# A change to a kernel

A Trainium2 kernel in Tile for eight cores. Each change is traced through the code before it is run; then its result is given, and at the end why.

## The inputs

From the reference program:

~~~python
D_MODEL = 1024
BATCH = 1
SEQ = 256
DEPTH = 2
N_MIXERS = 2
N_CONV_LAYERS = (DEPTH + 1) // 2
N_ATTN_LAYERS = DEPTH // 2
D_FF = 2816
CONV_WIDTH = 31
N_HEADS = 16
HEAD_DIM = D_MODEL // N_HEADS
D_ATTN = N_HEADS * HEAD_DIM
BLOCK_Q = 128
RMS_EPS = 1e-6
LN_EPS = 1e-5
kernel_name = "macaron_conv_stickbreaking_hybrid"
_first_inputs = setup_float32
_narrow_inputs = setup_float32
_drawn_inputs = setup_float32
def setup_float32(seed: int = 0) -> dict:
    key = jax.random.key(0)
    ks = jax.random.split(key, 16)
    f32 = jnp.float32
    nrm = lambda k, shape, scale: jax.random.normal(k, shape, f32) * scale
    return {
        "x": jax.random.normal(ks[0], (BATCH, SEQ, D_MODEL), f32),
        "norm_g": 1.0 + nrm(ks[1], (DEPTH, 3, D_MODEL), 0.01),
        "final_g": 1.0 + nrm(ks[2], (D_MODEL,), 0.01),
        "ffn_w_in": nrm(ks[3], (DEPTH, 2, D_MODEL, 2 * D_FF), D_MODEL ** -0.5),
        "ffn_w_out": nrm(ks[4], (DEPTH, 2, D_FF, D_MODEL), D_FF ** -0.5),
        "conv_w_pw1": nrm(ks[5], (N_CONV_LAYERS, D_MODEL, 2 * D_MODEL), D_MODEL ** -0.5),
        "conv_b_pw1": nrm(ks[6], (N_CONV_LAYERS, 2 * D_MODEL), 0.01),
        "conv_w_dw": nrm(ks[7], (N_CONV_LAYERS, CONV_WIDTH, D_MODEL), CONV_WIDTH ** -0.5),
        "conv_b_dw": nrm(ks[8], (N_CONV_LAYERS, D_MODEL), 0.01),
        "conv_ln_g": 1.0 + nrm(ks[9], (N_CONV_LAYERS, D_MODEL), 0.01),
        "conv_ln_b": nrm(ks[10], (N_CONV_LAYERS, D_MODEL), 0.01),
        "conv_w_pw2": nrm(ks[11], (N_CONV_LAYERS, D_MODEL, D_MODEL), D_MODEL ** -0.5),
        "conv_b_pw2": nrm(ks[12], (N_CONV_LAYERS, D_MODEL), 0.01),
        "attn_w_qkv": nrm(ks[13], (N_ATTN_LAYERS, D_MODEL, 3 * D_ATTN), D_MODEL ** -0.5),
        "attn_w_o": nrm(ks[14], (N_ATTN_LAYERS, D_ATTN, D_MODEL), D_ATTN ** -0.5),
    }
def setup_float32(seed=0):
    import zlib
    import numpy as np
    out = dict(_first_inputs(seed))
    spreads = {}
    factors = {'norm_g': 4.982,
     'final_g': 31.096,
     'conv_b_pw1': 8.0,
     'conv_b_dw': 14.248,
     'conv_ln_g': 38.644,
     'conv_ln_b': 40.73,
     'conv_b_pw2': 28.108}
    for name, (base, spread) in spreads.items():
        noise = np.random.default_rng([zlib.crc32(name.encode()), seed]).standard_normal(out[name].shape)
        drawn = base * np.exp(spread * noise) if base else spread * noise
        out[name] = __import__('jax').numpy.asarray(drawn.astype(out[name].dtype))
    for name, factor in factors.items():
        out[name] = (out[name] * factor).astype(out[name].dtype)
    return out
def setup_float32(seed=0):
    out = dict(_narrow_inputs(seed))
    wider = {'final_g': 6.31, 'conv_ln_g': 5.26, 'conv_ln_b': 5.12, 'conv_b_pw2': 5.22}
    for name, times in wider.items():
        mean = out[name].mean()
        out[name] = (mean + times * (out[name] - mean)).astype(out[name].dtype)
    return out
def setup_float32(seed=0):
    import zlib
    import numpy as np
    out = dict(_drawn_inputs(seed))
    spreads = {}
    factors = {}
    for name, (base, spread) in spreads.items():
        noise = np.random.default_rng([zlib.crc32(name.encode()), seed]).standard_normal(out[name].shape)
        drawn = base * np.exp(spread * noise) if base else spread * noise
        out[name] = __import__('jax').numpy.asarray(drawn.astype(out[name].dtype))
    for name, factor in factors.items():
        out[name] = (out[name] * factor).astype(out[name].dtype)
    return out
def setup_inputs():
    return {k: jnp.asarray(v).astype(jnp.bfloat16) for k, v in setup_float32(0).items()}
~~~

## The kernel

This version passes the check below.

~~~python
from concourse import bass, mybir
from concourse.masks import make_identity
BF = mybir.dt.bfloat16
F32 = mybir.dt.float32
ALU = mybir.AluOpType
ACT = mybir.ActivationFunctionType
AX = mybir.AxisListType
ALL = ("core_a", "core_b", "hbm")
KW = 31
N = 128
AG = "R p f -> S p R f"
A2A = "R p S f -> S p R f"
def input_shard_spec():
    return {
        "x": (None, None, ALL),
        "norm_g": (None, None, ALL),
        "final_g": (ALL,),
        "ffn_w_out": (None, None, ALL, None),
        "conv_w_dw": (None, None, ALL),
        "conv_b_dw": (None, ALL),
        "conv_ln_g": (None, ALL),
        "conv_ln_b": (None, ALL),
        "conv_b_pw2": (None, ALL),
        "conv_w_pw2": (None, None, ALL),
        "attn_w_o": (None, None, ALL),
    }
def kernel(tc, ins, outs):
    nc = tc.nc
    out = outs[0]
    V, S, PE, G = nc.vector, nc.scalar, nc.tensor, nc.gpsimd
    with (
        tc.sbuf_pool(name="w", bufs=1) as wp,
        tc.sbuf_pool(name="sb", bufs=1) as sb,
        tc.psum_pool(name="ps", bufs=1) as pp,
    ):
        cnt = [0]
        def T(pool, shape, dt, name, bufs=None, tag=None):
            cnt[0] += 1
            kw = dict(tag=tag or name, bufs=bufs) if bufs else {}
            return pool.tile(shape, dt, name=f"{name}_{cnt[0]}", **kw)
        xt = T(sb, [128, 2, 128], BF, "xt")
        nc.sync.dma_start(out=xt[:], in_=ins["x"][0].rearrange("(b p) d -> p b d", p=128))
        rowsg = T(sb, [6, 128], BF, "rowsg")
        S.dma_start(out=rowsg[:], in_=ins["norm_g"].rearrange("i j d -> (i j) d"))
        pid = nc.sync.partition_id()
        rows = T(sb, [64, 128], BF, "rows")
        fgr = T(sb, [1, 128], BF, "fgr")
        S.dma_start(out=rows[6:37, :], in_=ins["conv_w_dw"][0])
        S.dma_start(out=rows[0:1, :], in_=ins["conv_b_dw"][:, :])
        S.dma_start(out=rows[1:2, :], in_=ins["conv_ln_g"][:, :])
        S.dma_start(out=rows[2:3, :], in_=ins["conv_ln_b"][:, :])
        S.dma_start(out=rows[3:4, :], in_=ins["conv_b_pw2"][:, :])
        S.dma_start(out=fgr[:], in_=ins["final_g"].rearrange("(o d) -> o d", o=1))
        chunks = []
        def load(dst, src):
            chunks.append((dst, src))
        def plan_ffn(i, f):
            wi = T(wp, [128, 2, 8, 352], BF, f"wi{i}{f}")
            src = ins["ffn_w_in"][i, f].rearrange("(c p) (g n) -> p c g n", p=128, g=2)
            for gu in range(2):
                load(wi[:, gu], src[:, :, gu, bass.ds(pid * 352, 352)])
            wo = T(wp, [128, 3, 1024], BF, f"wo{i}{f}")
            v = ins["ffn_w_out"][i, f]
            load(wo[:, 0:2, :], v[0:256, :].rearrange("(j p) d -> p j d", p=128))
            load(wo[:96, 2, :], v[256:352, :])
            return wi, wo
        def plan_cols(t, src, ng):
            src = src.rearrange("(c p) (g n) -> p c g n", p=128, g=ng)
            for gu in range(ng):
                load(t[:, :, gu, :], src[:, :, gu, bass.ds(pid * 128, 128)])
        W = {}
        W[0, 0] = plan_ffn(0, 0)
        pw1 = T(wp, [128, 8, 2, 128], BF, "pw1")
        plan_cols(pw1, ins["conv_w_pw1"][0], 2)
        pw2 = T(wp, [128, 8, 128], BF, "pw2")
        load(pw2[:], ins["conv_w_pw2"][0].rearrange("(c p) n -> p c n", p=128))
        W[0, 1] = plan_ffn(0, 1)
        W[1, 0] = plan_ffn(1, 0)
        qkv = T(wp, [128, 8, 3, 128], BF, "qkv")
        plan_cols(qkv, ins["attn_w_qkv"][0], 3)
        wao = T(wp, [128, 8, 128], BF, "wao")
        load(wao[:], ins["attn_w_o"][0].rearrange("(c p) n -> p c n", p=128))
        W[1, 1] = plan_ffn(1, 1)
        def release(trigger=None, k=1):
            for _ in range(k):
                if not chunks:
                    return
                dst, src = chunks.pop(0)
                d = nc.sync.dma_start(out=dst, in_=src)
                if trigger is not None:
                    tc.add_manual_dep(
                        d.ins, trigger.ins.name,
                        mybir.DependencyInfo(mybir.DependencyClass.Sync, mybir.DependencyReason.DATA),
                        reason="load behind exchange",
                    )
        release(k=4)
        nc.sync.dma_start(
            out=rows[4:6, :],
            in_=ins["conv_b_pw1"].rearrange("o (g n) -> (o g) n", g=2)[:, bass.ds(pid * 128, 128)],
        )
        identb = T(sb, [128, 128], BF, "identb")
        identf = T(sb, [128, 128], F32, "identf")
        make_identity(nc, identb[:])
        make_identity(nc, identf[:])
        onesb = T(sb, [128, 1], BF, "onesb")
        onesf = T(sb, [128, 1], F32, "onesf")
        onesr = T(sb, [1, 128], BF, "onesr")
        ones128 = T(sb, [128, 128], F32, "ones128")
        nhalf = T(sb, [128, 1], F32, "nhalf")
        V.memset(onesb[:], 1.0)
        V.memset(onesf[:], 1.0)
        V.memset(onesr[:], 1.0)
        V.memset(ones128[:], 1.0)
        V.memset(nhalf[:], -0.5)
        maskb = T(sb, [128, 128], BF, "maskb")
        V.memset(maskb[:], 0.0)
        G.affine_select(out=maskb[:], in_=maskb[:], pattern=[[-1, 128]], compare_op=ALU.is_gt,
                        fill=-1e30, base=0, channel_multiplier=1)
        scan1 = T(sb, [128, 257], F32, "scan1")
        V.memset(scan1[:], 0.0)
        V.memset(scan1[:, 256:257], 1.0)
        upad = T(sb, [128, KW - 1 + 256], BF, "upad")
        V.memset(upad[:, 0:KW - 1], 0.0)
        kT = T(sb, [128, 2, 256], BF, "kT")
        V.memset(kT[:], 0.0)
        vt = T(sb, [128, 2, 2, 128], BF, "vt")
        V.memset(vt[:], 0.0)
        diag = T(sb, [128, KW, 128], BF, "diag")
        def psA(shape, dt=F32):
            return T(pp, shape, dt, "A", bufs=3)
        def psO(shape, dt=F32):
            return T(pp, shape, dt, "O", bufs=2)
        def psM(shape, dt=F32):
            return T(pp, shape, dt, "m", bufs=3)
        pg = psM([128, 6], BF)
        PE.transpose(pg[:], rowsg[:], identb[0:6, 0:6])
        g32 = T(sb, [128, 6], F32, "g32")
        V.tensor_scalar(out=g32[:], in0=pg[:], scalar1=32.0, scalar2=None, op0=ALU.mult)
        g16 = T(sb, [128, 6], F32, "g16")
        V.tensor_scalar(out=g16[:], in0=pg[:], scalar1=16.0, scalar2=None, op0=ALU.mult)
        prm = T(sb, [128, 37], F32, "prm")
        bgh = T(sb, [128, 1], F32, "bgh")
        fg = T(sb, [128, 128], F32, "fg")
        b_dw, ln_g, ln_b, b_pw2, b_v = (prm[:, k:k + 1] for k in range(5))
        def params():
            pt = psM([128, 37], BF)
            PE.transpose(pt[:], rows[0:37, :], identb[0:37, 0:37])
            V.tensor_copy(out=prm[:], in_=pt[:])
            V.tensor_scalar(out=bgh[:], in0=prm[:, 5:6], scalar1=0.5, scalar2=None, op0=ALU.mult)
            for k in range(KW):
                V.tensor_scalar(out=diag[:, k, :], in0=identb[:], scalar1=prm[:, 6 + k:7 + k], scalar2=None, op0=ALU.mult)
            fgp = psM([128, 128])
            PE.matmul(fgp[:], onesr[:], fgr[:], start=True, stop=True)
            V.tensor_copy(out=fg[:], in_=fgp[:])
        rec = {}
        for s in range(2):
            for k in range(6):
                rec["x", k, s] = T(sb, [128, 8, N], BF, "XG")
                rec["s", k, s] = T(sb, [128, 8, 1], F32, "ST")
            for k in (0, 2, 3, 5):
                rec["p", k, s] = T(sb, [128, 8, N], BF, "P2")
            rec["ln", s] = T(sb, [128, 8, 2], F32, "LN")
            rec["cv", s] = T(sb, [128, 8, N], BF, "CV")
            rec["at", s] = T(sb, [128, 8, N], BF, "AT")
            rec["f", s] = T(sb, [128, 8, 65], F32, "FN")
        with tc.collective(replica_groups=[list(range(8))], shared_outs=[r[:] for r in rec.values()], sems=len(rec)) as cc:
            free = list(cc.sems)
            def send(key, src, a2a=False, loads=0):
                dst = rec[key][:]
                sem = free.pop()
                kw = {"rearrange": A2A} if a2a else {"repeat": AG}
                inc = cc.remote_dma_broadcast_einops(dst, src, remote_sem=sem, **kw)
                trig = cc.last_trigger
                cc.wait_inc(sem, inc, acquire=[dst])
                if loads:
                    release(trig, loads)
            def colsum(key, eps):
                t = T(sb, [128, 1], F32, "rt", bufs=4)
                V.tensor_reduce(out=t[:], in_=rec[key][:, :, 0], axis=AX.X, op=ALU.add)
                if eps:
                    V.tensor_scalar(out=t[:], in0=t[:], scalar1=eps[0], scalar2=eps[1], op0=ALU.mult, op1=ALU.add)
                o = T(sb, [128, 1], F32, "rc", bufs=4)
                G.tensor_tensor(out=o[:], in0=t[:], in1=nhalf[:], op=ALU.pow)
                return o
            def bcast(p, col):
                dg = T(sb, [128, 128], F32, "dg", bufs=4)
                V.tensor_scalar(out=dg[:], in0=identf[:], scalar1=col[:, 0:1], scalar2=None, op0=ALU.mult)
                PE.matmul(p, ones128[:], dg[:], start=True, stop=True)
            def stream(s):
                t0 = s * N
                sl = slice(t0, t0 + N)
                resid = T(sb, [128, N], F32, "resid")
                def sbt(name, dt=F32, bufs=4, shape=(128, N)):
                    return T(sb, list(shape), dt, name, bufs=bufs)
                def send_x(k, xg):
                    send(("x", k, s), xg[:], loads=1)
                    sq = sbt("sq", BF)
                    S.activation(sq[:], resid[:], ACT.Square)
                    p = psM([128, 1])
                    PE.matmul(p[:], sq[:], onesb[:], start=True, stop=True)
                    st = sbt("st", shape=(128, 1))
                    V.tensor_scalar(out=st[:], in0=p[:], scalar1=1024e-6 / 8, scalar2=None, op0=ALU.add)
                    send(("s", k, s), st[:])
                def rstd(k, row=True):
                    rc = colsum(("s", k, s), None)
                    if not row:
                        return rc
                    p = psM([128, N])
                    bcast(p[:], rc)
                    R = sbt("R")
                    S.activation(R[:], p[:], ACT.Copy)
                    return R, rc
                def ffn(k, w):
                    X = rec["x", k, s]
                    wi, wo = w
                    last = k == 5
                    ps = []
                    us = []
                    R = rc = None
                    for j in range(3):
                        m = 128 if j < 2 else 96
                        p = psA([128, 2, N])
                        for gu in range(2):
                            for c in range(8):
                                PE.matmul(p[:m, gu, :], wi[:, gu, c, 128 * j:128 * j + m], X[:, c, :], start=c == 0, stop=c == 7)
                        if R is None:
                            R, rc = rstd(k)
                        t = sbt("t")
                        V.tensor_tensor(out=t[:m], in0=p[:m, 0, :], in1=R[:m], op=ALU.mult)
                        g = sbt("s")
                        S.activation(g[:m], t[:m], ACT.Silu)
                        u = sbt("u", BF, bufs=6)
                        V.tensor_tensor(out=u[:m], in0=p[:m, 1, :], in1=g[:m], op=ALU.mult)
                        us.append(u)
                    ob = sbt("ob", BF, bufs=2, shape=(128, 8, N))
                    for hh in range(2):
                        p = psO([128, 4, N])
                        for q in range(4):
                            r = 4 * hh + q
                            for j in range(3):
                                m = 128 if j < 2 else 96
                                PE.matmul(p[:, q, :], wo[:m, j, 128 * r:128 * r + 128], us[j][:m], start=j == 0, stop=j == 2)
                        if hh == 0:
                            S.activation(ob[:, 0:4, :], p[:], ACT.Copy)
                        else:
                            V.tensor_copy(out=ob[:, 4:8, :], in_=p[:])
                    send(("p", k, s), ob[:], a2a=True, loads=1)
                    if last:
                        return rc
                    rg = sbt("rg")
                    V.tensor_scalar(out=rg[:], in0=resid[:], scalar1=g32[:, k + 1:k + 2], scalar2=None, op0=ALU.mult)
                    return R, rg
                def ffn_end(k, R, rg):
                    Pr = rec["p", k, s]
                    p = psM([128, N])
                    for r in range(8):
                        PE.matmul(p[:], identb[:], Pr[:, r, :], start=r == 0, stop=r == 7)
                    t1 = sbt("t1")
                    V.tensor_tensor(out=t1[:], in0=p[:], in1=R[:], op=ALU.mult)
                    xg = sbt("xg", BF)
                    V.scalar_tensor_tensor(out=xg[:], in0=t1[:], scalar=g16[:, k + 1:k + 2], in1=rg[:], op0=ALU.mult, op1=ALU.add)
                    V.scalar_tensor_tensor(out=resid[:], in0=t1[:], scalar=0.5, in1=resid[:], op0=ALU.mult, op1=ALU.add)
                    send_x(k + 1, xg)
                p = psM([128, 128], BF)
                PE.transpose(p[:], xt[:, s, :], identb[:])
                xg = sbt("xg", BF)
                V.tensor_scalar(out=xg[:], in0=p[:], scalar1=g32[:, 0:1], scalar2=None, op0=ALU.mult)
                S.activation(resid[:], p[:], ACT.Copy)
                send_x(0, xg)
                if s == 1:
                    params()
                yield
                R, rg = ffn(0, W[0, 0])
                yield
                ffn_end(0, R, rg)
                yield
                X = rec["x", 1, s]
                p = psA([128, 2, N])
                for gu in (1, 0):
                    for c in range(8):
                        PE.matmul(p[:, gu, :], pw1[:, c, gu, :], X[:, c, :], start=c == 0, stop=c == 7)
                R, _ = rstd(1)
                tg = sbt("t")
                V.tensor_tensor(out=tg[:], in0=p[:, 1, :], in1=R[:], op=ALU.mult)
                th = sbt("s")
                S.activation(th[:], tg[:], ACT.Tanh, bias=bgh[:], scale=0.5)
                tv = sbt("t")
                V.tensor_tensor(out=tv[:], in0=p[:, 0, :], in1=R[:], op=ALU.mult)
                sg = sbt("t")
                V.tensor_scalar(out=sg[:], in0=th[:], scalar1=0.5, scalar2=0.5, op0=ALU.mult, op1=ALU.add)
                V.scalar_tensor_tensor(out=upad[:, KW - 1 + t0:KW - 1 + t0 + N], in0=tv[:], scalar=b_v, in1=sg[:],
                                       op0=ALU.add, op1=ALU.mult)
                pc = psA([128, N])
                for k in range(KW):
                    PE.matmul(pc[:], diag[:, k, :], upad[:, t0 + k:t0 + k + N], start=k == 0, stop=k == KW - 1)
                uc = sbt("uc", bufs=2)
                S.activation(uc[:], pc[:], ACT.Identity, bias=b_dw)
                uq = sbt("uq", bufs=2)
                S.activation(uq[:], pc[:], ACT.Square, bias=b_dw)
                p = psM([128, 2])
                PE.matmul(p[:, 0:1], uc[:], onesf[:], start=True, stop=True)
                PE.matmul(p[:, 1:2], uq[:], onesf[:], start=True, stop=True)
                st = sbt("st2", shape=(128, 2))
                V.tensor_copy(out=st[:], in_=p[:])
                send(("ln", s), st[:])
                yield
                L = rec["ln", s]
                me = sbt("me", shape=(128, 2))
                V.tensor_reduce(out=me[:], in_=L[:].rearrange("p r a -> p a r"), axis=AX.X, op=ALU.add)
                V.tensor_scalar(out=me[:], in0=me[:], scalar1=1.0 / 1024, scalar2=None, op0=ALU.mult)
                var = sbt("var", shape=(128, 1))
                V.tensor_tensor(out=var[:], in0=me[:, 0:1], in1=me[:, 0:1], op=ALU.mult)
                V.tensor_tensor(out=var[:], in0=me[:, 1:2], in1=var[:], op=ALU.subtract)
                V.tensor_scalar(out=var[:], in0=var[:], scalar1=0.0, scalar2=1e-5, op0=ALU.max, op1=ALU.add)
                rl = sbt("rc", shape=(128, 1))
                G.tensor_tensor(out=rl[:], in0=var[:], in1=nhalf[:], op=ALU.pow)
                pm = psA([128, 2, N])
                bcast(pm[:, 1, :], me)
                bcast(pm[:, 0, :], rl)
                y = sbt("t")
                V.tensor_tensor(out=y[:], in0=uc[:], in1=pm[:, 1, :], op=ALU.subtract)
                y2 = sbt("t")
                V.tensor_tensor(out=y2[:], in0=y[:], in1=pm[:, 0, :], op=ALU.mult)
                v = sbt("u", BF, bufs=6)
                S.activation(v[:], y2[:], ACT.Silu, bias=ln_b, scale=ln_g)
                send(("cv", s), v[:], loads=1)
                rb = sbt("rg")
                V.tensor_scalar(out=rb[:], in0=resid[:], scalar1=b_pw2, scalar2=None, op0=ALU.add)
                yield
                p = psM([128, N])
                for c in range(8):
                    PE.matmul(p[:], pw2[:, c, :], rec["cv", s][:, c, :], start=c == 0, stop=c == 7)
                V.tensor_tensor(out=resid[:], in0=p[:], in1=rb[:], op=ALU.add)
                xg = sbt("xg", BF)
                V.tensor_scalar(out=xg[:], in0=resid[:], scalar1=g32[:, 2:3], scalar2=None, op0=ALU.mult)
                send_x(2, xg)
                yield
                R, rg = ffn(2, W[0, 1])
                yield
                ffn_end(2, R, rg)
                yield
                R, rg = ffn(3, W[1, 0])
                yield
                ffn_end(3, R, rg)
                yield
                X = rec["x", 4, s]
                p = psA([128, 2, N])
                for gu in (0, 1):
                    for c in range(8):
                        PE.matmul(p[:, gu, :], qkv[:, c, gu, :], X[:, c, :], start=c == 0, stop=c == 7)
                pv = psA([128, 128])
                for c in range(8):
                    PE.matmul(pv[:], X[:, c, :], qkv[:, c, 2, :], start=c == 0, stop=c == 7)
                R, rc = rstd(4)
                qT = sbt("qT", BF, bufs=2)
                V.tensor_tensor(out=qT[:], in0=p[:, 0, :], in1=R[:], op=ALU.mult)
                for h in range(2):
                    hs = slice(64 * h, 64 * h + 64)
                    V.tensor_tensor(out=kT[hs, h, sl], in0=p[hs, 1, :], in1=R[hs, :], op=ALU.mult)
                for h in range(2):
                    hs = slice(64 * h, 64 * h + 64)
                    S.activation(vt[:, s, h, hs], pv[:, hs], ACT.Copy, scale=rc[:, 0:1])
                kb = s + 1
                nk = 128 * kb
                pz = psA([128, 2, 256])
                for h in range(2):
                    if s:
                        PE.matmul(pz[:, h, 0:128], qT[:], kT[:, h, 0:128], start=True, stop=True)
                    PE.matmul(pz[:, h, nk - 128:nk], identb[:], maskb[:], start=True, stop=False)
                    PE.matmul(pz[:, h, nk - 128:nk], qT[:], kT[:, h, nk - 128:nk], start=False, stop=True)
                om = sbt("om", bufs=2, shape=(128, 2, 257))
                V.memset(om[:, :, nk:nk + 1], 0.0)
                P = sbt("P", bufs=2, shape=(128, 2, 257))
                a = sbt("a", BF, bufs=2, shape=(128, 2, 256))
                po = psM([128, N])
                for h in range(2):
                    S.activation(om[:, h, 0:nk], pz[:, h, 0:nk], ACT.Tanh, scale=0.0625)
                    V.tensor_scalar(out=om[:, h, 0:nk], in0=om[:, h, 0:nk], scalar1=-0.5, scalar2=0.5, op0=ALU.mult, op1=ALU.add)
                    V.tensor_tensor_scan(out=P[:, h, 0:nk + 1][:, ::-1], data0=om[:, h, 0:nk + 1][:, ::-1],
                                         data1=scan1[:, 256 - nk:257][:, ::-1], initial=0.0, op0=ALU.mult, op1=ALU.add)
                    V.tensor_tensor(out=a[:, h, 0:nk], in0=P[:, h, 1:nk + 1], in1=P[:, h, 0:nk], op=ALU.subtract)
                    pa = psA([128, 2, 128], BF)
                    for q in range(kb):
                        PE.transpose(pa[:, q, :], a[:, h, 128 * q:128 * q + 128], identb[:])
                    aT = sbt("aT", BF, bufs=2, shape=(128, 2, 128))
                    S.activation(aT[:, 0:kb, :], pa[:, 0:kb, :], ACT.Copy)
                    for q in range(kb):
                        PE.matmul(po[:], vt[:, q, h, :], aT[:, q, :], start=h == 0 and q == 0, stop=h == 1 and q == kb - 1)
                oT = sbt("oT", BF, bufs=2)
                V.tensor_copy(out=oT[:], in_=po[:])
                send(("at", s), oT[:], loads=1)
                yield
                p = psM([128, N])
                for c in range(8):
                    PE.matmul(p[:], wao[:, c, :], rec["at", s][:, c, :], start=c == 0, stop=c == 7)
                V.tensor_tensor(out=resid[:], in0=p[:], in1=resid[:], op=ALU.add)
                xg = sbt("xg", BF)
                V.tensor_scalar(out=xg[:], in0=resid[:], scalar1=g32[:, 5:6], scalar2=None, op0=ALU.mult)
                send_x(5, xg)
                yield
                rc = ffn(5, W[1, 1])
                residT = sbt("residT", bufs=2)
                p = psM([128, 128])
                PE.transpose(p[:], resid[:], identf[:])
                S.activation(residT[:], p[:], ACT.Copy)
                rh = sbt("rh", bufs=2, shape=(128, 1))
                V.tensor_scalar(out=rh[:], in0=rc[:], scalar1=0.5, scalar2=None, op0=ALU.mult)
                yield
                Pr = rec["p", 5, s]
                p = psM([128, 128])
                for r in range(8):
                    PE.matmul(p[:], Pr[:, r, :], identb[:], start=r == 0, stop=r == 7)
                xf = sbt("xf", bufs=2)
                V.scalar_tensor_tensor(out=xf[:], in0=p[:], scalar=rh[:], in1=residT[:], op0=ALU.mult, op1=ALU.add)
                pay = sbt("pay", bufs=2, shape=(128, 65))
                sq = sbt("sqf", bufs=2)
                S.activation(sq[:], xf[:], ACT.Square, accum_out=pay[:, 64:65])
                V.tensor_tensor(out=pay[:, 0:64].bitcast(BF), in0=xf[:], in1=fg[:], op=ALU.mult)
                send(("f", s), pay[:])
                yield
                F = rec["f", s]
                ss = sbt("rt", shape=(128, 1))
                V.tensor_reduce(out=ss[:], in_=F[:, :, 64], axis=AX.X, op=ALU.add)
                V.tensor_scalar(out=ss[:], in0=ss[:], scalar1=1.0 / 1024, scalar2=1e-6, op0=ALU.mult, op1=ALU.add)
                rf = sbt("rc", shape=(128, 1))
                G.tensor_tensor(out=rf[:], in0=ss[:], in1=nhalf[:], op=ALU.pow)
                o = sbt("o", BF, bufs=2, shape=(128, 8, 128))
                V.tensor_scalar(out=o[:], in0=F[:, :, 0:64].bitcast(BF), scalar1=rf[:], scalar2=None, op0=ALU.mult)
                nc.sync.dma_start(out=out[0, sl, :], in_=o[:].rearrange("p r d -> p (r d)"))
            gens = [stream(0), stream(1)]
            while gens:
                for g in list(gens):
                    try:
                        next(g)
                    except StopIteration:
                        gens.remove(g)
            assert not chunks
~~~

## The check

Each version is built for the chip and then run in the instruction-level simulator with its race detector on. The run must end, and the outputs must be finite and agree with the reference within bounds. A version can fail by a data race, a semaphore race, a deadlock, NaN or inf, wrong values, a read of memory that it has not written, or a refusal by the build. The simulator fills memory that was never written with NaN and refuses most reads of bytes that still belong to an earlier tile. Tile gives a tile its slot at its first write; tiles of one tag take their slots in the order in which the code first writes them, while other ready work may be reordered; a deadlock over slots is found when the kernel is built.

## Change 1, to the kernel above

~~~diff
--- before.py
+++ after.py
@@ -43,6 +43,9 @@
         rowsg = T(sb, [6, 128], BF, "rowsg")
         S.dma_start(out=rowsg[:], in_=ins["norm_g"].rearrange("i j d -> (i j) d"))
         pid = nc.sync.partition_id()
+        warm = T(sb, [128, 1], F32, "warm")
+        V.memset(warm[:], 0.0)
+        S.activation(warm[:], warm[:], ACT.Silu)
         rows = T(sb, [64, 128], BF, "rows")
         fgr = T(sb, [1, 128], BF, "fgr")
         S.dma_start(out=rows[6:37, :], in_=ins["conv_w_dw"][0])
@@ -57,8 +60,9 @@
         def plan_ffn(i, f):
             wi = T(wp, [128, 2, 8, 352], BF, f"wi{i}{f}")
             src = ins["ffn_w_in"][i, f].rearrange("(c p) (g n) -> p c g n", p=128, g=2)
-            for gu in range(2):
-                load(wi[:, gu], src[:, :, gu, bass.ds(pid * 352, 352)])
+            for ch in ((0, 8),) if (i, f) == (0, 0) else ((0, 4), (4, 8)):
+                for gu in range(2):
+                    load(wi[:, gu, ch[0]:ch[1]], src[:, ch[0]:ch[1], gu, bass.ds(pid * 352, 352)])
             wo = T(wp, [128, 3, 1024], BF, f"wo{i}{f}")
             v = ins["ffn_w_out"][i, f]
             load(wo[:, 0:2, :], v[0:256, :].rearrange("(j p) d -> p j d", p=128))
@@ -93,7 +97,7 @@
                         mybir.DependencyInfo(mybir.DependencyClass.Sync, mybir.DependencyReason.DATA),
                         reason="load behind exchange",
                     )
-        release(k=4)
+        release(k=2)
         nc.sync.dma_start(
             out=rows[4:6, :],
             in_=ins["conv_b_pw1"].rearrange("o (g n) -> (o g) n", g=2)[:, bass.ds(pid * 128, 128)],
@@ -106,6 +110,11 @@
         onesf = T(sb, [128, 1], F32, "onesf")
         onesr = T(sb, [1, 128], BF, "onesr")
         ones128 = T(sb, [128, 128], F32, "ones128")
+        meanf = T(sb, [128, 1], F32, "meanf")
+        V.memset(meanf[:], 1.0 / 1024)
+        lneps = T(sb, [128, 2], F32, "lneps")
+        V.memset(lneps[:, 0:1], 0.0)
+        V.memset(lneps[:, 1:2], 1e-5 / 8)
         nhalf = T(sb, [128, 1], F32, "nhalf")
         V.memset(onesb[:], 1.0)
         V.memset(onesf[:], 1.0)
@@ -127,11 +136,11 @@
         V.memset(vt[:], 0.0)
         diag = T(sb, [128, KW, 128], BF, "diag")
         def psA(shape, dt=F32):
-            return T(pp, shape, dt, "A", bufs=3)
+            return T(pp, shape, dt, "A", bufs=4)
         def psO(shape, dt=F32):
             return T(pp, shape, dt, "O", bufs=2)
         def psM(shape, dt=F32):
-            return T(pp, shape, dt, "m", bufs=3)
+            return T(pp, shape, dt, "m", bufs=2)
         pg = psM([128, 6], BF)
         PE.transpose(pg[:], rowsg[:], identb[0:6, 0:6])
         g32 = T(sb, [128, 6], F32, "g32")
@@ -147,11 +156,15 @@
             PE.transpose(pt[:], rows[0:37, :], identb[0:37, 0:37])
             V.tensor_copy(out=prm[:], in_=pt[:])
             V.tensor_scalar(out=bgh[:], in0=prm[:, 5:6], scalar1=0.5, scalar2=None, op0=ALU.mult)
-            for k in range(KW):
-                V.tensor_scalar(out=diag[:, k, :], in0=identb[:], scalar1=prm[:, 6 + k:7 + k], scalar2=None, op0=ALU.mult)
             fgp = psM([128, 128])
             PE.matmul(fgp[:], onesr[:], fgr[:], start=True, stop=True)
             V.tensor_copy(out=fg[:], in_=fgp[:])
+        def build_diag():
+            for k in range(KW):
+                if k % 2:
+                    V.tensor_scalar(out=diag[:, k, :], in0=identb[:], scalar1=prm[:, 6 + k:7 + k], scalar2=None, op0=ALU.mult)
+                else:
+                    S.activation(diag[:, k, :], identb[:], ACT.Copy, scale=prm[:, 6 + k:7 + k])
         rec = {}
         for s in range(2):
             for k in range(6):
@@ -183,24 +196,22 @@
                 G.tensor_tensor(out=o[:], in0=t[:], in1=nhalf[:], op=ALU.pow)
                 return o
             def bcast(p, col):
-                dg = T(sb, [128, 128], F32, "dg", bufs=4)
-                V.tensor_scalar(out=dg[:], in0=identf[:], scalar1=col[:, 0:1], scalar2=None, op0=ALU.mult)
-                PE.matmul(p, ones128[:], dg[:], start=True, stop=True)
+                PE.matmul(p, col[:, 0:1].to_broadcast([128, 128]), identf[:], start=True, stop=True)
             def stream(s):
                 t0 = s * N
                 sl = slice(t0, t0 + N)
                 resid = T(sb, [128, N], F32, "resid")
-                def sbt(name, dt=F32, bufs=4, shape=(128, N)):
-                    return T(sb, list(shape), dt, name, bufs=bufs)
+                def sbt(name, dt=F32, bufs=4, shape=(128, N), tag=None):
+                    return T(sb, list(shape), dt, name, bufs=bufs, tag=tag)
                 def send_x(k, xg):
-                    send(("x", k, s), xg[:], loads=1)
+                    send(("x", k, s), xg[:], loads=1 if k else 0)
                     sq = sbt("sq", BF)
                     S.activation(sq[:], resid[:], ACT.Square)
                     p = psM([128, 1])
                     PE.matmul(p[:], sq[:], onesb[:], start=True, stop=True)
                     st = sbt("st", shape=(128, 1))
                     V.tensor_scalar(out=st[:], in0=p[:], scalar1=1024e-6 / 8, scalar2=None, op0=ALU.add)
-                    send(("s", k, s), st[:])
+                    send(("s", k, s), st[:], loads=1 if k else 2 * s)
                 def rstd(k, row=True):
                     rc = colsum(("s", k, s), None)
                     if not row:
@@ -217,21 +228,23 @@
                     ps = []
                     us = []
                     R = rc = None
-                    for j in range(3):
-                        m = 128 if j < 2 else 96
-                        p = psA([128, 2, N])
+                    for js in ((0, 1), (2,)):
+                        m = 128 if js[0] == 0 else 96
+                        nj = len(js)
+                        p = psA([128, 2, nj, N])
                         for gu in range(2):
-                            for c in range(8):
-                                PE.matmul(p[:m, gu, :], wi[:, gu, c, 128 * j:128 * j + m], X[:, c, :], start=c == 0, stop=c == 7)
+                            for q, j in enumerate(js):
+                                for c in range(8):
+                                    PE.matmul(p[:m, gu, q, :], wi[:, gu, c, 128 * j:128 * j + m], X[:, c, :], start=c == 0, stop=c == 7)
                         if R is None:
                             R, rc = rstd(k)
-                        t = sbt("t")
-                        V.tensor_tensor(out=t[:m], in0=p[:m, 0, :], in1=R[:m], op=ALU.mult)
-                        g = sbt("s")
+                        t = sbt("t2", shape=(128, nj, N), bufs=3, tag=f"t{nj}")
+                        V.tensor_tensor(out=t[:m], in0=p[:m, 0], in1=R[:m].unsqueeze(1).to_broadcast([m, nj, N]) if nj > 1 else R[:m].unsqueeze(1), op=ALU.mult)
+                        g = sbt("s2", shape=(128, nj, N), bufs=3, tag=f"s{nj}")
                         S.activation(g[:m], t[:m], ACT.Silu)
-                        u = sbt("u", BF, bufs=6)
-                        V.tensor_tensor(out=u[:m], in0=p[:m, 1, :], in1=g[:m], op=ALU.mult)
-                        us.append(u)
+                        u = sbt("u2", BF, bufs=3, shape=(128, nj, N), tag=f"u{nj}")
+                        V.tensor_tensor(out=u[:m], in0=p[:m, 1], in1=g[:m], op=ALU.mult)
+                        us += [u[:, q, :] for q in range(nj)]
                     ob = sbt("ob", BF, bufs=2, shape=(128, 8, N))
                     for hh in range(2):
                         p = psO([128, 4, N])
@@ -239,7 +252,7 @@
                             r = 4 * hh + q
                             for j in range(3):
                                 m = 128 if j < 2 else 96
-                                PE.matmul(p[:, q, :], wo[:m, j, 128 * r:128 * r + 128], us[j][:m], start=j == 0, stop=j == 2)
+                                PE.matmul(p[:, q, :], wo[:m, j, 128 * r:128 * r + 128], us[j][:m, :], start=j == 0, stop=j == 2)
                         if hh == 0:
                             S.activation(ob[:, 0:4, :], p[:], ACT.Copy)
                         else:
@@ -271,6 +284,8 @@
                     params()
                 yield
                 R, rg = ffn(0, W[0, 0])
+                if s == 1:
+                    build_diag()
                 yield
                 ffn_end(0, R, rg)
                 yield
@@ -294,24 +309,22 @@
                 for k in range(KW):
                     PE.matmul(pc[:], diag[:, k, :], upad[:, t0 + k:t0 + k + N], start=k == 0, stop=k == KW - 1)
                 uc = sbt("uc", bufs=2)
-                S.activation(uc[:], pc[:], ACT.Identity, bias=b_dw)
+                V.tensor_scalar(out=uc[:], in0=pc[:], scalar1=b_dw, scalar2=None, op0=ALU.add)
                 uq = sbt("uq", bufs=2)
                 S.activation(uq[:], pc[:], ACT.Square, bias=b_dw)
                 p = psM([128, 2])
-                PE.matmul(p[:, 0:1], uc[:], onesf[:], start=True, stop=True)
-                PE.matmul(p[:, 1:2], uq[:], onesf[:], start=True, stop=True)
+                PE.matmul(p[:, 0:1], uc[:], meanf[:], start=True, stop=True)
+                PE.matmul(p[:, 1:2], uq[:], meanf[:], start=True, stop=True)
                 st = sbt("st2", shape=(128, 2))
-                V.tensor_copy(out=st[:], in_=p[:])
-                send(("ln", s), st[:])
+                V.tensor_tensor(out=st[:], in0=p[:], in1=lneps[:], op=ALU.add)
+                send(("ln", s), st[:], loads=1)
                 yield
                 L = rec["ln", s]
                 me = sbt("me", shape=(128, 2))
                 V.tensor_reduce(out=me[:], in_=L[:].rearrange("p r a -> p a r"), axis=AX.X, op=ALU.add)
-                V.tensor_scalar(out=me[:], in0=me[:], scalar1=1.0 / 1024, scalar2=None, op0=ALU.mult)
                 var = sbt("var", shape=(128, 1))
-                V.tensor_tensor(out=var[:], in0=me[:, 0:1], in1=me[:, 0:1], op=ALU.mult)
-                V.tensor_tensor(out=var[:], in0=me[:, 1:2], in1=var[:], op=ALU.subtract)
-                V.tensor_scalar(out=var[:], in0=var[:], scalar1=0.0, scalar2=1e-5, op0=ALU.max, op1=ALU.add)
+                V.scalar_tensor_tensor(out=var[:], in0=me[:, 0:1], scalar=me[:, 0:1], in1=me[:, 1:2], op0=ALU.mult, op1=ALU.subtract)
+                V.tensor_scalar(out=var[:], in0=var[:], scalar1=-1.0, scalar2=1e-5, op0=ALU.mult, op1=ALU.max)
                 rl = sbt("rc", shape=(128, 1))
                 G.tensor_tensor(out=rl[:], in0=var[:], in1=nhalf[:], op=ALU.pow)
                 pm = psA([128, 2, N])
~~~

### Trace

1. The hunks in order.
 - `warm` [128,1] F32: a memset and an in-place Silu.
 - `plan_ffn` cuts three of the four `wi` loads into four chunks each.
 - `release(k=4)` becomes `release(k=2)`.
 - `meanf` and `lneps` are added.
 - PSUM tags: A 3→4, m 3→2, O stays 2.
 - The diagonal build leaves `params` for `build_diag`, half of it on ScalarE.
 - `bcast` multiplies a broadcast column by `identf`; tag "dg" disappears.
 - `sbt` gains `tag`; `send_x` spreads its loads over two sends.
 - `ffn` processes j=0,1 together and then j=2, with tags `t{nj}`, `s{nj}`, `u{nj}`.
 - `build_diag()` is called in stream 1 after `ffn(0)`.
 - `uc` moves to VectorE, the layer-norm statistics are rescaled, and the "ln" send carries a load.

2. `warm`. `V.memset(warm[:], 0.0)` writes all 128 rows before `S.activation(warm[:], warm[:], ACT.Silu)` reads them. Nothing reads the result. The input and output are the same bytes, element for element.

3. Chunk numbering. Does every weight get its load in the code before its first read? The list is: 1-2 wi00, 3-4 wo00, 5-6 pw1, 7 pw2, 8-11 wi01, 12-13 wo01, 14-17 wi10, 18-19 wo10, 20-22 qkv, 23 wao, 24-27 wi11, 28-29 wo11. That is 29 in all.
 - Start: 1-2. Stream 0 `send_x(0)`: none. Stream 1: the "x" send gives 0 and the "s" send gives `2 * s` = 2, so 3-4.
 - `ffn(0)` of stream 0 follows stream 1's first segment, so wo00 is already written in code. Its "p" send releases 5; stream 1 releases 6.
 - `send_x(1)`: 7,8 and then 9,10. The conv segment reads pw1 (5-6) and its "ln" sends release 11 and 12. The "cv" sends release 13 and 14.
 - pw2 (7) is ready. `send_x(2)`: 15,16 and 17,18. `ffn(2)` needs 8-13, which are released. Its sends release 19 and 20.
 - `send_x(3)`: 21-24. `ffn(3)` needs 14-19, and 19 came one segment earlier. Its sends release 25 and 26. `send_x(4)`: 27,28, then 29.
 - qkv, wao and W[1,1] are all released before use. Later calls return at `if not chunks`, and `assert not chunks` holds.

4. Can the delayed wo00 load form a cycle? Chunks 3-4 depend on the trigger of stream 1's "s" send. That send needs `st` from `xt` and `resid`, not any ffn product. The `rows[4:6, :]` load precedes it on the sync queue. No edge leads back.

5. The split `wi` chunks write `wi[:, gu, 0:4]` and `wi[:, gu, 4:8]` from source shapes [128,4,352]. Four pieces cover 2×8×352 exactly, without overlap.

6. PSUM: 4+2+2 = 8 banks. The tile `[128, 2, 2, 128]` in F32 is 2048 bytes, one bank. Each of the four (gu,q) groups runs c=0..7 to its stop before the next start. The Trainium skill, on PSUM, states that a first matmul clears the bits of the whole bank but not the data. The finished groups lose nothing, and no group in that bank is open at the time.

7. Could two "m" slots deadlock? Sequences to try: `pt`, `fgp`; the transpose and then the sum in `send_x`; `rstd`'s tile and then the tile in `ffn_end`; `rstd(4)`'s tile and then `po`. Each is read by an evacuation that needs no later "m" tile. `po` stays open across both heads, but the loop allocates only A tiles. With four A slots, attention holds `p`, `pv`, `pz` and `pa`. The first two drain once `rstd(4)` arrives, which depends on no later A tile.

8. `bcast`. Out[i,j] = Σ_k col[k]·I[k,j] = col[j], which equals the former ones-by-diagonal product. Operands are F32 from SBUF, [128,128] each, with the stationary one using a zero element step along the free dimension. The partition step remains one row. The Trainium skill's SBUF page demands a single-row step of dim 0 alone; later dims are element steps. It does not say that a zero step is refused in the stationary operand, so a small legality risk stays here. `ones128` is left unread.

9. `ffn` operands. For nj=2: `p[:m, 0]` is [128,2,128], and R is broadcast to that shape. For nj=1: [96,1,128] on both sides. Only one input is in PSUM. `us` holds three views; `us[2][:96, :]` reads only the rows written with m=96. R is assigned before its first use.

10. Tags. `t{nj}` yields "t2" and "t1". `ffn_end` already has `sbt("t1")`, default bufs=4, while the new one says bufs=3. Both tiles are 512 bytes per partition. Slot order follows code order: the ffn tile is freed by Silu, the `ffn_end` tile by two VectorE reads. Neither depends on a later "t1", so a shared ring of 3 or 4 does not deadlock. Whether the builder objects to two counts under one tag is not shown. "s1", "s2", "u1", "u2" collide with nothing; "st2" is distinct.

11. Space. Weights 83968 bytes; constants and residuals about 16672; receive buffers 53824; rotating tiles about 50944, including the 9984 of new `t2/s2/u2/s1/u1`. The total is about 205408 against about 212,800 usable, about 7,400 bytes free.

12. `build_diag`. `prm` is written by `params()` in stream 1's first segment; the build comes in stream 1's second; the first conv read is in stream 0's fourth. k=0..30 covers even indices on ScalarE and odd ones on VectorE, all 31 of them. The scale is a [128,1] F32 pointer, which the Trainium skill's ScalarE page allows.

13. Layer-norm. Each core sends sum/1024 + 0 and sumsq/1024 + 1e-5/8. Eight cores give mean and E[x²]+1e-5. Then `var` = mean² − (E+ε); times −1, max 1e-5, gives max(E−mean²+ε, ε), the same as before. `lneps` has both columns written. `st` adds one PSUM and one SBUF operand. `uc` adds `b_dw` in F32, and both readers of `pc` are ordered by Tile.

14. Weighing. Load order, banks, slots, algebra and space all close on printed lines. Two points rest on the builder: the mixed counts under "t1" and the zero-step stationary operand. Either would be a build refusal. The riskiest access is the wo00 read in `ffn(0)` after the reduced initial release, closed by `loads=1 if k else 2 * s`. The forecast is a pass, with a refusal as the next likeliest result.

Verdict before the run: it passes the check (chance of passing: 77 in 100).

### Result

The version was refused by the build.

~~~text
AssertionError: In a pool, same tags must have the same bufs, align_bytes and offset, but bufs 4 != 3 or align_bytes 32 != 32 or offset None != None for t1
~~~

## Trying a fix

Step 10 found it: under tag "t1" the bufs 4 of the message belong to `sbt("t1")` in `ffn_end`, and the 3 to `tag=f"t{nj}"` with `nj` = 1. The two uses need separate tags. No other printed tag mixes counts.

~~~diff
--- before.py
+++ after.py
@@ -239,5 +239,5 @@
                         if R is None:
                             R, rc = rstd(k)
-                        t = sbt("t2", shape=(128, nj, N), bufs=3, tag=f"t{nj}")
+                        t = sbt("t2", shape=(128, nj, N), bufs=3, tag=f"tf{nj}")
                         V.tensor_tensor(out=t[:m], in0=p[:m, 0], in1=R[:m].unsqueeze(1).to_broadcast([m, nj, N]) if nj > 1 else R[:m].unsqueeze(1), op=ALU.mult)
                         g = sbt("s2", shape=(128, nj, N), bufs=3, tag=f"s{nj}")
~~~

The ffn tiles take the unused tags "tf1" and "tf2", each always with bufs=3, so "t1" keeps only bufs=4. The separate ring adds 3 × 512 = 1536 bytes per partition, and step 11's total becomes about 206944 of about 212,800. The refusal came early enough to hide the zero-step stationary operand of `bcast` and the two "m" slots, neither of which is run yet; both traces close, so a pass is likely. Chance of passing: 86 in 100.

The patched version passed the check.

The run confirms that splitting the tag cures the fault for the check, the only place where it shows; the patched version was not run on a chip. No order is added and no part of the change is given up. The price is 1536 bytes per partition for a ring of its own. Asking for `bufs=4` where `nj` is 1, or renaming the `ffn_end` tag, would also remove the mismatch; neither was tried. The zero-step operand and the two "m" slots passed in the same run, untested alone.

## Why change 1 failed

Within one pool, every tile of a tag must ask for the same `bufs`, `align_bytes` and offset; the rule comes from the message, and here only `bufs` differs. `T` sends a computed tag and a name used as a tag into the same namespace through `tag=tag or name`. Before the change the ffn tile was `sbt("t")`, so only the `ffn_end` tile used the tag "t1".

On a chip. The build refuses this version, so no program exists and nothing reaches a chip.

The trace in hindsight. Step 10 found the exact pair and then tested only for a slot deadlock. It spoke of "a shared ring of 3 or 4" without asking how one tag could have two counts, and left the builder's view as "not shown". Step 14 kept that as a mere risk, yet forecast a pass while saying that slots close.

The space sum in step 11 recounts correctly for a shared ring of four: 83968, 53824 and 50944 bytes. The load numbering in step 3 also recounts, though chunk 19 goes out in the `ffn(2)` segment, two segments before `ffn(3)` and not one; the order still holds. The second doubt did not come true in the check: the zero-step operand of `bcast` is unchanged in the patched version, which passed.

To carry over. When a change builds tag names with a format string, expand every value and compare each result with the existing names in that pool; if one coincides, `bufs`, `align_bytes` and offset must all be equal, or the build refuses the kernel.
